# A change to a kernel

A Trainium2 kernel in raw Bass. Each change is traced through the code before it is run; then its result is given, and at the end why.

## The inputs

From the reference program:

~~~python
D_MODEL = 1024
BATCH = 1
SEQ = 1024
DEPTH = 1
D_CONV = D_MODEL // 2
D_ATTN = D_MODEL - D_CONV
D_MIX = D_CONV + D_ATTN
HEAD_DIM = 64
N_HEADS = D_ATTN // HEAD_DIM
CONV_GROUPS = D_CONV // HEAD_DIM
CONV_WIDTH = 3
ROPE_DIM = HEAD_DIM // 4
ROPE_THETA = 500000.0
N_IDX_HEADS = 8
IDX_DIM = 64
TOPK_MAX = 256
Q_BLOCK = 128
EPS = 1e-6
kernel_name = "hybrid_conv_dsa_parallel_heads"
SPLIT_SIZES = [D_CONV, D_CONV, D_CONV, D_CONV,
               D_ATTN, D_ATTN, D_ATTN, D_ATTN,
               N_IDX_HEADS * IDX_DIM, IDX_DIM, N_IDX_HEADS]
D_IN = sum(SPLIT_SIZES)
_drawn_inputs = setup_inputs
def setup_inputs(seed: int = 0) -> dict:
    key = jax.random.key(seed)
    ks = jax.random.split(key, 14)
    f32 = jnp.float32
    x = jax.random.normal(ks[0], (BATCH, SEQ, D_MODEL), f32)
    c = jax.random.normal(ks[1], (BATCH, D_MODEL), f32)
    offsets = jax.random.randint(ks[2], (BATCH, 1), 0, 1024, dtype=jnp.int32)
    positions = (jnp.arange(SEQ, dtype=jnp.int32)[None, :] + offsets).astype(jnp.int32)
    w_ada = jax.random.normal(ks[3], (D_MODEL, 3 * D_MODEL), f32) * (0.5 * D_MODEL ** -0.5)
    b_ada = jax.random.normal(ks[4], (3 * D_MODEL,), f32) * 0.1
    norm_in = 1.0 + 0.05 * jax.random.normal(ks[5], (D_MODEL,), f32)
    w_in = jax.random.normal(ks[6], (D_MODEL, D_IN), f32) * (D_MODEL ** -0.5)
    conv_w = jax.random.normal(ks[7], (CONV_WIDTH, D_CONV), f32) * (CONV_WIDTH ** -0.5)
    conv_b = jax.random.normal(ks[8], (D_CONV,), f32) * 0.02
    gn_conv = 1.0 + 0.05 * jax.random.normal(ks[9], (D_CONV,), f32)
    gn_attn = 1.0 + 0.05 * jax.random.normal(ks[10], (D_ATTN,), f32)
    w_out = jax.random.normal(ks[11], (D_MIX, D_MODEL), f32) * (D_MIX ** -0.5)
    norm_f = 1.0 + 0.05 * jax.random.normal(ks[12], (D_MODEL,), f32)
    return {"x": x, "c": c, "positions": positions, "w_ada": w_ada, "b_ada": b_ada,
            "norm_in": norm_in, "w_in": w_in, "conv_w": conv_w, "conv_b": conv_b,
            "gn_conv": gn_conv, "gn_attn": gn_attn, "w_out": w_out, "norm_f": norm_f}
def setup_inputs(seed=0):
    import zlib
    import numpy as np
    out = dict(_drawn_inputs(seed))
    spreads = {}
    factors = {'conv_b': 8.0, 'gn_conv': 7.071, 'gn_attn': 7.071}
    for name, (base, spread) in spreads.items():
        noise = np.random.default_rng([zlib.crc32(name.encode()), seed]).standard_normal(out[name].shape)
        drawn = base * np.exp(spread * noise) if base else spread * noise
        out[name] = __import__('jax').numpy.asarray(drawn.astype(out[name].dtype))
    for name, factor in factors.items():
        out[name] = (out[name] * factor).astype(out[name].dtype)
    return out
~~~

## The kernel

This version passes the check below. Parts that the changes do not touch are left out, as marked.

~~~python
from contextlib import ExitStack
import numpy as np
import concourse.bass as bass
from concourse import mybir
P = 128
D = 1024
S = 1024
KT = D // P
NB = S // P
HD = 64
NH = 8
NIH = 8
NT = 4
ROPE = 16
TOPK = 256
ROUND = 8
HALF = 512
# ... lines 18 to 33 left out
V_FREQ, V_SIGN, V_EPS, V_COLS = 56, 57, 58, 64
def two_pi_parts():
    left, parts = 2 * np.pi, []
    for _ in range(3):
        m, e = np.frexp(left)
# ... lines 39 to 46 stand in the diff
STARTS = {s: 512 * i for i, s in enumerate(("cb", "cc", "cu", "cz", "aq", "ak", "av", "az", "iq"))}
# ... lines 48 to 57 stand in the diff
        ("cu", 0): [("vt", 3)],
    }
    for t in range(NT):
        n = UNIT[("cz", t)] + 1
        after.setdefault(UNITS[n], []).append(("cn", t))
    out = []
    for n, u in enumerate(UNITS):
        out.append(("unit", n))
# ... lines 66 to 74 stand in the diff
HALVINGS = 10
# ... lines 76 to 84 left out
def build(nc, a):
    with ExitStack() as ctx:
        base = 16512
        used = [0]
        def at(name, shape, dt, kb):
            off = base + int(kb * 1024)
            assert off % 32 == 0
            return nc.alloc_sbuf_tensor_at(name, shape, dt, offset=off)
        def sem(name):
            return ctx.enter_context(nc.semaphore(name))
        arena = ctx.enter_context(nc.sbuf_tensor("arena", [P, 207 * 256], F32))
        hH = at("hH", [P, KT, S], F32R, 0)
        hL = at("hL", [P, KT, S], F32R, 32)
        wo = at("wo", [P, KT, D], F32, 32)
        raw = at("raw", [P, NRAW, KT, P], F32, 64)
        wH = at("wH", [P, 2, KT, P], F32R, 76)
        wL = at("wL", [P, 2, KT, P], F32R, 84)
        bias = at("bias", [P, 36 * P], BF16, 92)
        score = at("score", [P, 33 * P], F32, 93.5)
        identF = at("identF", [P, P], F32, 110)
# ... lines 105 to 112 left out
        lo, step, hi, cand, count, good, need, most = (srch[:, NI * k:NI * k + NI] for k in range(8))
# ... lines 114 to 124 left out
        xin = at("xin", [P, NB, D], F32, 113)
# ... lines 126 to 148 stand in the diff
        convc = at("convc", [P, S], F32, 145)
# ... lines 150 to 168 left out
        delta = at("delta", [16, NB], F32, 188)
# ... lines 170 to 179 stand in the diff
        normf = at("normf", [P, D], F32, 101)
        xe = at("xe", [P, 2, D], F32, 121)
        oe = at("oe", [P, 2, D], F32, 129)
        te = at("te", [P, 2, D], F32, 137)
# ... lines 184 to 194 stand in the diff
        s_ones = sem("s_ones"); s_csilu = sem("s_csilu"); s_sumsq = sem("s_sumsq")
# ... lines 196 to 199 left out
        s_red = sem("s_red"); s_trig = sem("s_trig"); s_tab = sem("s_tab")
        s_raw = [sem(f"s_raw{i}") for i in range(NRAW)]
# ... lines 202 to 210 stand in the diff
        s_range = sem("s_range"); s_halve = sem("s_halve"); s_count = sem("s_count"); s_need = sem("s_need")
# ... lines 212 to 217 left out
        s_stack = [sem(f"s_stack{i}") for i in range(2)]
# ... lines 219 to 226 left out
        s_gacc = sem("s_gacc"); s_gp = sem("s_gp"); s_grow = sem("s_grow"); s_gout = sem("s_gout")
        s_gate = sem("s_gate"); s_nf = sem("s_nf"); s_bg = sem("s_bg")
        s_yH = sem("s_yH"); s_yL = sem("s_yL"); s_op = sem("s_op"); s_og = sem("s_og")
        s_xe = [sem("s_xe0"), sem("s_xe1")]
        s_res = sem("s_res"); s_fsq = sem("s_fsq"); s_fv = sem("s_fv"); s_fs = sem("s_fs")
# ... lines 232 to 239 stand in the diff
        def bias_of(i):
            o = (i * (i + 1) // 2) * P
            return bias[:, o:o + (i + 1) * P]
        def rows(h):
            return slice(HD * (h % 2), HD * (h % 2) + HD)
# ... lines 245 to 251 left out
        SLOTS = []
# ... lines 253 to 260 left out
        SLOT_AT = {u: n for n, u in enumerate(SLOTS)}
        def prob_of(sb, b):
            o = sum(4 * sb + x + 1 for x in range(b)) * P
# ... lines 264 to 274 stand in the diff
            engine.tensor_tensor(hL[:, kt, :], xT[:, kt, :], hH[:, kt, :].bitcast(F32), ALU.subtract).then_inc(done, 1)
        block = ctx.enter_context(nc.Block())
        @block.sync
        def _(sp):
            sp.dma_start(vec[:], a["vecs"]).then_inc(s_const, 16)
            sp.dma_start(identF[:], a["ident_f"]).then_inc(s_const, 16)
            sp.dma_start(pairs[:], a["pairs"]).then_inc(s_const, 16)
            def load(n):
# ... lines 283 to 289 stand in the diff
            for kt in range(KT):
# ... lines 291 to 302 left out
            def load_gate(kt):
                if kt >= 4:
                    sp.wait_ge(s_gacc, kt - 3)
                sp.dma_start(gw[:, kt % 4, :], w_ada[kt, :, 2 * D:3 * D]).then_inc(s_gw[kt % 4], 16)
# ... lines 307 to 394 stand in the diff
                if h == 2:
                    for ct in range(KT):
                        sp.dma_start(wo[:, ct, :], a["w_out"][P * ct:P * ct + P, :]).then_inc(s_wo, 16)
            sp.wait_ge(s_tp, len(CH))
            sp.dma_start(normf[:], a["norm_f"].rearrange("(o n) -> o n", o=1).broadcast_to([P, D])).then_inc(s_nf, 16)
# ... lines 400 to 411 left out
        def _(pe):
            pe.wait_ge(s_const, 16 * 3)
            for kt in range(KT):
# ... lines 415 to 418 left out
                for t in range(NB):
                    mm = pe.transpose(two(2 * (kt % 4))[:, P * t:P * t + P], xin[:, t, P * kt:P * kt + P], identF[:])
                mm.then_inc(s_xtp, 1)
            pe.wait_ge(s_acc, KT)
            pe.wait_ge(s_ones, 1)
            pe.wait_ge(s_xt, KT)
            for j in range(2 * KT):
                mm = pe.matmul(ps[:, 0, j:j + 1], acc[:, P * j:P * j + P], onesF[:], start=(j == 0), stop=True,
# ... lines 427 to 433 stand in the diff
                    pe.wait_ge(s_evac, n - 1)
                if n == 0:
                    pe.wait_ge(s_h, 1)
# ... lines 437 to 444 stand in the diff
                            if kt in HL_POOL:
# ... lines 446 to 454 stand in the diff
                            scored += 1
                mm.then_inc(s_unit, 1)
            def index_scores(i, h):
                n = (i + 1) * P
# ... lines 459 to 475 stand in the diff
                    unit(n)
# ... lines 477 to 483 stand in the diff
                    pe.wait_ge(s_iw, 1)
                    for half in range(2):
                        mm = pe.matmul(ps[0:1, 4 + half, :], onesF[:], gacc[:, HALF * half:HALF * half + HALF], start=True, stop=True)
                    mm.then_inc(s_gp, 1)
                elif kind == "vt":
# ... lines 489 to 493 left out
                    for b in range(NB):
                        mm = pe.transpose(two(4 + 2 * (n % 2))[:, P * b:P * b + P], vst[:, n % 2, P * b:P * b + P], identF[:])
                    mm.then_inc(s_vt, 1)
                elif kind == "cn":
# ... lines 498 to 502 left out
                    for half in range(2):
                        mm = pe.matmul(ps[:, 4 + half, :], pairs[:], conv0[:, HALF * half:HALF * half + HALF], start=True, stop=True)
# ... lines 505 to 619 left out
        def _(act):
            A = nc.scalar.activation
# ... lines 622 to 629 left out
            A(rstd, sumsq, ACT.Sqrt).then_inc(s_std, 1)
            for kt in range(KT):
                act.wait_ge(s_xtp, kt + 1)
                A(xT[:, kt, :], two(2 * (kt % 4)), ACT.Copy).then_inc(s_xt, 1)
            def split_high(n):
# ... lines 635 to 642 stand in the diff
                act.wait_ge(s_h, kt + 1)
                A(hH[:, kt, :], xT[:, kt, :], ACT.Copy).then_inc(s_hH, 1)
            def evacuate(n):
                sec, t = UNITS[n]
# ... lines 647 to 660 stand in the diff
                elif sec == "cc":
# ... lines 662 to 665 left out
                    A(convc[:], src, ACT.Copy).then_inc(s_evac, 1)
                elif sec == "cu":
                    if t == 0:
                        act.wait_ge(s_vt, NT)
# ... lines 670 to 686 stand in the diff
                  scale=vec[:, V_CW + 8 + t:V_CW + 9 + t]).then_inc(s_cvt, 1)
                A(conv1[:], convs[:, 1:1 + S], ACT.Copy, scale=vec[:, V_CW + 4 + t:V_CW + 5 + t]).then_inc(s_cvt, 1)
                act.wait_ge(s_cvy, 2 * t + 1)
                A(conv1[:], convs[:, 0:S], ACT.Copy, scale=vec[:, V_CW + t:V_CW + 1 + t]).then_inc(s_cvt, 1)
# ... lines 691 to 693 left out
            A(tabS[:], ang[:], ACT.Sin).then_inc(s_trig, 1)
            A(turns[:], ang[:], ACT.Abs).then_inc(own_act, 1)
            act.wait_ge(s_red, 2)
            A(tabC[:], turns[:], ACT.Sin).then_inc(s_trig, 1)
# ... lines 698 to 714 stand in the diff
                        act.wait_ge(s_idx, u + 1)
                        if u >= 2:
# ... lines 717 to 724 stand in the diff
                    for g in range(2):
                        A(VV[:, :, 2 * n + g, HD * g:HD * g + HD], src[:, :, g, :], ACT.Copy).then_inc(s_vh, 1)
                    for g in range(2):
                        mm = A(vfull[:, :, 2 * n + g, HD - HD * g:2 * HD - HD * g], src[:, :, g, :], ACT.Copy)
                    mm.then_inc(s_v, 1)
                elif kind == "cn":
                    act.wait_ge(s_cvp, n + 1)
# ... lines 732 to 746 stand in the diff
# ... lines 747 to 749 left out
                A(prob_of(sb, i % 4), two(2 * (u % 2))[:, 0:(i + 1) * P], ACT.Exp, bias=nmx[:, u:u + 1], scale=-1.0,
# ... lines 751 to 824 left out
        def _(dve):
            v = nc.vector
            chain = [0]
            def link(ins):
                chain[0] += 1
                ins.then_inc(own_dve, 1)
                dve.wait_ge(own_dve, chain[0])
# ... lines 832 to 871 left out
            v.tensor_scalar(turns[:], turns[:], -1.0, float(np.pi / 2), ALU.mult, ALU.add).then_inc(s_red, 1)
# ... lines 873 to 884 stand in the diff
            wg = wsgn[:].rearrange("p b h -> p (b h)")
            link(v.tensor_scalar(wg, iwp, 0.0, 2.0, ALU.is_ge, ALU.mult))
            link(v.tensor_scalar(wg, wg, 1.0, None, ALU.subtract))
            v.scalar_tensor_tensor(wf, iwp, IDX_SCALE, wg, ALU.mult, ALU.mult).then_inc(s_iw, 1)
            def gate_sum(kt):
                dve.wait_ge(s_gw[kt % 4], 16 * (kt // 4 + 1))
                if kt == 0:
                    v.tensor_scalar(gacc[:], gw[:, 0, :], csilu[:, 0:1], None, ALU.mult).then_inc(s_gacc, 1)
                else:
# ... lines 894 to 914 stand in the diff
                    u = NIH * (i - 2) + h
# ... lines 916 to 918 left out
                    else:
                        dve.wait_ge(s_score, u)
                        v.scalar_tensor_tensor(score_of(i), relu[:, u % 2, 0:n], wsgn[:, i, h:h + 1], score_of(i),
                                               ALU.mult, ALU.add).then_inc(s_score, 1)
                b = i - IDX_BLOCKS[0]
# ... lines 924 to 929 stand in the diff
                link(v.tensor_scalar(step, step, 0.5, None, ALU.mult))
                link(v.memset(hi, -TAKEN))
                dve.wait_ge(s_caus, NI)
                with dve.Fori(0, HALVINGS):
                    v.tensor_tensor(cand, lo, step, ALU.add).then_inc(s_halve, 1)
# ... lines 935 to 967 left out
            def top_keys(i):
# ... lines 969 to 971 left out
                with dve.Fori(0, dve.value_load(rounds[0:1, b:b + 1], min_val=1, max_val=TOPK // ROUND)):
# ... lines 973 to 981 left out
# ... lines 982 to 988 stand in the diff
# ... lines 989 to 992 left out
            def row_max(u):
                i = u % NB
                dve.wait_ge(s_lg, u + 1)
                src = two(2 * (u % 2))[:, 0:(i + 1) * P]
# ... lines 997 to 1095 left out
        @block.gpsimd
# ... lines 1097 to 1105 stand in the diff
            for kt in HL_POOL:
                low_h(g, pool, kt, s_hLp)
# ... lines 1108 to 1119 stand in the diff
                        pool.wait_ge(s_cvt, 3 * t + 2)
                        g.tensor_tensor(conv0[:], conv0[:], conv1[:], ALU.add).then_inc(s_cvy, 1)
# ... lines 1122 to 1127 left out
                elif kind == "idx":
                    pool.wait_ge(s_score, NIH * (n - 1))
                    pool.wait_ge(s_range, 2 * (n - 1))
# ... lines 1131 to 1138 stand in the diff
                    g.tensor_tensor(convb[:], convb[:], conv1[:], ALU.mult).then_inc(own_pool, 1)
# ... lines 1140 to 1154 left out
                if kind == "vt":
                    for e in range(2):
                        pool.wait_ge(s_vh, 2 * n + e + 1)
                        pool.wait_ge(s_v, n + 1)
                        o = HD - HD * e
# ... lines 1160 to 1168 stand in the diff
                    z = ya[:, t, HALF * half:HALF * half + HALF]
                    if t:
                        pool.wait_ge(s_yn, t)
                    mm = g.tensor_tensor(ysq[half][:], z, z, ALU.mult)
                mm.then_inc(s_ysq, 1)
            def pair_scale(t):
                for half in range(2):
                    z = ya[:, t, HALF * half:HALF * half + HALF]
                    pool.wait_ge(s_yrs, 2 * t + half + 1)
                    mm = g.tensor_tensor(z, z, ysq[half][:], ALU.mult)
# ... lines 1179 to 1192 left out
INPUTS = ("x", "positions", "w_ada", "w_out", "norm_f", "b_gate", "w_ik", "w_units", "vecs", "ident_f",
          "pairs", "sel", "delta")
def kernel(x, c, positions, w_ada, b_ada, norm_in, w_in, conv_w, conv_b, gn_conv, gn_attn, w_out, norm_f):
    import concourse.bacc as bacc
    from concourse.bass_utils import run_bass_kernel_spmd
# ... lines 1198 to 1204 stand in the diff
    for at, v in ((V_C, c), (V_NORM, norm_in), (V_BSH, b_ada[:D]), (V_BSC, b_ada[D:2 * D]), (V_CW, conv_w),
                  (V_CB, conv_b), (V_GC, gn_conv), (V_GA, gn_attn)):
# ... lines 1207 to 1218 stand in the diff
        "sel": np.where(np.arange(16)[:, None] // NB == np.arange(P)[None, :] // HD, HD * EPS, 0.0).astype(np.float32),
        "delta": (np.arange(16)[:, None] % NB == np.arange(NB)[None, :]).astype(np.float32),
# ... lines 1221 to 1223 left out
    aps = {k: nc.dram_tensor("in_" + k, arrays["in_" + k].shape, mybir.dt.from_np(arrays["in_" + k].dtype),
                             kind="ExternalInput").ap() for k in INPUTS}
# ... lines 1226 to 1228 left out
~~~

## The check

Each version is built for the chip and then run in the instruction-level simulator with its race detector on. The run must end, and the outputs must be finite and agree with the reference within bounds. A version can fail by a data race, a semaphore race, a deadlock, NaN or inf, wrong values, a read of memory that it has not written, or a refusal by the build. The simulator fills memory that was never written with NaN and refuses most reads of bytes that still belong to an earlier tile.

## Change 1, to the kernel above

~~~diff
--- before.py
+++ after.py
@@ -39,8 +39,8 @@
         parts.append(float(np.round(m * 256) / 256 * 2.0 ** e))
         left -= parts[-1]
     return parts + [float(left)]
-UNITS = ([("ik", 0)] + [("aq", t) for t in range(NT)] + [("iq", t) for t in range(NT)]
-         + [("ak", t) for t in range(NT)] + [("av", t) for t in range(NT)]
+UNITS = ([("ik", 0)] + [("iq", t) for t in range(NT)] + [("aq", 0), ("ak", 0)]
+         + [("aq", t) for t in range(1, NT)] + [("ak", t) for t in range(1, NT)] + [("av", t) for t in range(NT)]
          + [(s, t) for t in range(NT) for s in ("cc", "cu", "cb", "cz")] + [("az", t) for t in range(NT)])
 NU = len(UNITS)
 UNIT = {u: n for n, u in enumerate(UNITS)}
@@ -48,10 +48,11 @@
 NRAW = 2
 def schedule():
     after = {
-        ("aq", 0): [("iwt", 0)],
-        ("aq", 3): [("gate", 0)],
-        ("ak", 2): [("idx", 2), ("idx", 3)],
-        ("ak", 3): [("idx", 4), ("idx", 5), ("idx", 6), ("idx", 7)],
+        ("iq", 0): [("iwt", 0)],
+        ("iq", 3): [("gate", 0)],
+        ("aq", 0): [("idx", 2), ("idx", 3)],
+        ("ak", 0): [("idx", 4), ("idx", 5)],
+        ("aq", 1): [("idx", 6), ("idx", 7)],
         ("av", 2): [("vt", 0)],
         ("av", 3): [("vt", 1)],
         ("cc", 0): [("vt", 2)],
@@ -66,9 +67,27 @@
         out += after.get(u, [])
     return out
 SCHEDULE = schedule()
-EARLY = UNIT[("av", 0)]
-SPLITS = {("unit", UNIT[("iq", 1)]): "aq", ("unit", UNIT[("ak", 1)]): "iq", ("unit", UNIT[("cc", 0)]): "ak"}
-SCORES_IN = {UNIT[("ak", 3)]: (2, 8), UNIT[("av", 0)]: (4, 0), UNIT[("av", 1)]: (6, 0)}
+TURNED = [u for u in UNITS if u[0] in ("iq", "aq", "ak")]
+TURN_AT = {u: m for m, u in enumerate(TURNED)}
+NR = HD - ROPE
+IQ0 = TOPK
+HIGHS = {}
+for _u in TURNED:
+    HIGHS.setdefault(UNITS[UNIT[_u] + 1] if _u[1] == 0 else _u, []).append(TURN_AT[_u])
+SPILLS = {}
+for _u in TURNED:
+    SPILLS.setdefault(UNIT[_u] + (3 if _u[1] == 0 else 2), []).append(TURN_AT[_u])
+def pieces(t):
+    out, j = [], P * (t - 1)
+    while j < P * t:
+        h, d = divmod(j, NR)
+        n = min(NR - d, P * t - j)
+        out.append((h, ROPE + d, j - P * (t - 1), n))
+        j += n
+    return out
+def spilled(m):
+    return 16 * sum(4 if TURNED[x][1] == 0 else 2 * len(pieces(TURNED[x][1])) for x in range(m % 2, m + 1, 2))
+SCORES_IN = {UNIT[("ak", 0)]: (2, 4), UNIT[("aq", 1)]: (4, 0), UNIT[("aq", 2)]: (6, 0)}
 HL_POOL = (2, 5)
 IDX_BLOCKS = range(TOPK // P, NB)
 NI = len(IDX_BLOCKS)
@@ -126,23 +145,23 @@
         xT = at("xT", [P, KT, S], F32, 145)
         wa = [at(f"wa{i}", [P, 2 * D], F32, kb) for i, kb in enumerate((177, 185, 93, 101))]
         acc = at("acc", [P, 2 * D], F32, 193)
-        iqs = at("iqs", [P, NIH, S], F32R, 113)
+        iqs = at("iqs", [P, NIH, S - IQ0], F32R, 113)
         iks1 = at("iks1", [P, S], F32R, 145)
         iks2 = at("iks2", [P, S], F32R, 149)
-        Taqk = at("Taqk", [P, NT, S], F32, 153)
-        Tiq = at("Tiq", [P, NT, S], F32, 93.5)
-        T = {"iq": Tiq, "aq": Taqk, "ak": Taqk}
-        cx = at("cx", [P, S], F32, 169)
-        cs = at("cs", [P, S], F32, 173)
+        T = [at(f"T{i}", [P, S], F32, kb) for i, kb in enumerate((153, 157))]
+        swap = at("swap", [P, S], F32, 161)
+        Tik = at("Tik", [P, S], F32, 165)
+        kiH = at("kiH", [P, S], F32R, 137)
+        kiL = at("kiL", [P, S], F32R, 141)
         tabC = at("tabC", [P, S], F32, 177)
         tabS = at("tabS", [P, S], F32, 181)
-        Tik = at("Tik", [P, S], F32, 185)
         hlH = [at(f"hlH{i}", [P, S], F32R, kb) for i, kb in enumerate((189, 72))]
         hlL = [at(f"hlL{i}", [P, S], F32R, kb) for i, kb in enumerate((193, 185))]
         relu = at("relu", [P, 2, S], F32, 197)
         posi = at("posi", [P, S], I32, 169)
         ang = at("ang", [P, S], F32, 173)
         turns = at("turns", [P, S], F32, 189)
+        swapk = at("swapk", [P, S], F32, 197)
         VV = at("VV", [P, NB, NH, 2 * HD], F32R, 113)
         vfull = at("vfull", [P, NB, NH, 2 * HD], F32, 113)
         vst = at("vst", [P, 2, S], F32, 145)
@@ -170,10 +189,10 @@
         dT = at("dT", [16, P], F32, 188.25)
         ya = at("ya", [P, NT, S], F32, 64)
         ysq = [at(f"ysq{i}", [P, HALF], F32, kb) for i, kb in enumerate((186, 205))]
-        gw = at("gw", [P, 4, D], F32, 113)
-        gacc = at("gacc", [P, D], F32, 129)
-        bgate = at("bgate", [1, D], F32, 133)
-        grow = at("grow", [1, D], F32, 137)
+        gw = at("gw", [P, 4, D], F32, 93.5)
+        gacc = at("gacc", [P, D], F32, 201)
+        bgate = at("bgate", [1, D], F32, 169)
+        grow = at("grow", [1, D], F32, 173)
         gate = at("gate", [P, D], F32, 106)
         yH = [at(f"yH{i}", [P, KT, P], F32R, kb) for i, kb in enumerate((145, 153, 161, 113))]
         yL = [at(f"yL{i}", [P, KT, P], F32R, kb) for i, kb in enumerate((149, 157, 165, 117))]
@@ -184,11 +203,9 @@
         ps = ctx.enter_context(nc.psum_tensor("ps", [P, 8, HALF], F32))
         def two(b):
             return ps[:, b:b + 2, :].rearrange("p b n -> p (b n)")
-        dx = nc.dram_tensor("rope_x", [3, NH, ROPE, S], F32).ap()
-        dp = nc.dram_tensor("rope_partner", [3, NH, ROPE, S], F32).ap()
-        dr = nc.dram_tensor("rope_rotated", [3, NH, ROPE, S], F32).ap()
+        diq = nc.dram_tensor("turned_iq", [2, NIH, ROPE, S - IQ0], F32).ap()
         dgate = nc.dram_tensor("gate_row", [D], F32).ap()
-        dqk = nc.dram_tensor("qk_halves", [2, 2, NT, P, S], F32).ap()
+        dqk = nc.dram_tensor("qk_halves", [2, 2, NH, HD, S], F32).ap()
         s_const = sem("s_const"); s_pos = sem("s_pos")
         s_x = [sem(f"s_x{t}") for t in range(NB)]
         s_wa = [sem(f"s_wa{i}") for i in range(4)]
@@ -202,9 +219,9 @@
         s_wH = sem("s_wH"); s_wL = sem("s_wL")
         s_unit = sem("s_unit"); s_evac = sem("s_evac")
         s_iwt = sem("s_iwt"); s_iw = sem("s_iw")
-        s_cx = sem("s_cx"); s_rot = sem("s_rot"); s_back = sem("s_back"); s_bounce = sem("s_bounce")
+        s_rot = sem("s_rot"); s_iqr = sem("s_iqr")
         s_kiH = sem("s_kiH"); s_kiL = sem("s_kiL"); s_kidup = sem("s_kidup")
-        s_splH = sem("s_splH"); s_splL = sem("s_splL")
+        s_splH = sem("s_splH"); s_splL = sem("s_splL"); s_splP = sem("s_splP")
         s_spill = [sem("s_spill0"), sem("s_spill1")]
         s_idx = sem("s_idx"); s_relu = sem("s_relu"); s_score = sem("s_score")
         s_caus = sem("s_caus"); s_round = sem("s_round"); s_mask = sem("s_mask")
@@ -232,8 +249,6 @@
         s_fin = sem("s_fin")
         s_out = [sem("s_out0"), sem("s_out1")]
         own_act = sem("own_act"); own_dve = sem("own_dve"); own_pool = sem("own_pool")
-        SECT = {"aq": 0, "iq": 1, "ak": 2}
-        NBOUNCE = 6
         def score_of(i):
             o = (i * (i + 1) // 2 - 3) * P
             return score[:, o:o + (i + 1) * P]
@@ -264,11 +279,17 @@
             return prob[sb][:, o:o + (4 * sb + b + 1) * P]
         def slot_bank(u):
             return 4 + SLOT_AT[u] % 2
-        def section_low(engine, waits, sec, t):
-            m = NT * SECT[sec] + t
+        def cols_of(m):
+            return slice(IQ0, S) if TURNED[m][0] == "iq" else slice(0, S)
+        def turned_low(engine, waits, m, done):
             waits.wait_ge(s_splH, m + 1)
-            engine.tensor_tensor(hlL[m % 2][:], T[sec][:, t, :], hlH[m % 2][:].bitcast(F32),
-                                 ALU.subtract).then_inc(s_splL, 1)
+            c = cols_of(m)
+            engine.tensor_tensor(hlL[m % 2][:, c], T[m % 2][:, c], hlH[m % 2][:, c].bitcast(F32), ALU.subtract).then_inc(done, 1)
+        def wait_low(waits, m):
+            if m < NT:
+                waits.wait_ge(s_splL, m + 1)
+            else:
+                waits.wait_ge(s_splP, m + 1 - NT)
         def low_h(engine, waits, kt, done):
             waits.wait_ge(s_h, kt + 1)
             waits.wait_ge(s_hH, kt + 1)
@@ -283,7 +304,7 @@
                 if NRAW <= n < NU + NRAW:
                     sp.wait_ge(s_wL, n - NRAW + 1)
                 if n == 0:
-                    sp.dma_start(raw[:, 0, :, 0:72], a["w_ik"]).then_inc(s_raw[0], 16)
+                    sp.dma_start(raw[:, 0, :, :], a["w_ik"]).then_inc(s_raw[0], 16)
                 else:
                     sp.dma_start(raw[:, n % NRAW, :, :], a["w_units"][n - 1]).then_inc(s_raw[n % NRAW], 16)
             w_ada = a["w_ada"].rearrange("(k p) n -> k p n", p=P)
@@ -307,88 +328,68 @@
             sp.wait_ge(s_xt, KT)
             for kt in range(4):
                 load_gate(kt)
-            sp.dma_start(bgate[:], a["b_gate"].rearrange("(o n) -> o n", o=1)).then_inc(s_bg, 16)
-            def rope_out(sec):
-                sp.wait_ge(s_evac, UNIT[(sec, NT - 1)] + 1)
-                k = SECT[sec]
-                for odd in range(2):
-                    b = HD * odd
-                    for (lo, n, dst, to) in ((0, 16, dx, 0), (0, 8, dp, 8), (8, 8, dp, 0)):
-                        sp.dma_start(dst[k, odd::2, to:to + n, :].rearrange("t r s -> r t s"),
-                                     T[sec][b + lo:b + lo + n, :, :]).then_inc(s_bounce, 16)
-                sp.wait_ge(s_bounce, 16 * NBOUNCE * (k + 1) + 32 * k)
-                sp.wait_ge(s_back, 16 if k == 0 else 16 + 32 * k)
-                sp.dma_start(cx[:], dx[k].rearrange("h r s -> (h r) s")).then_inc(s_cx, 16)
-                sp.dma_start(cs[:], dp[k].rearrange("h r s -> (h r) s")).then_inc(s_cx, 16)
-            def rope_back(sec):
-                k = SECT[sec]
-                sp.wait_ge(s_rot, k + 2)
-                sp.dma_start(dr[k].rearrange("h r s -> (h r) s"), cx[:]).then_inc(s_bounce, 32)
-                sp.wait_ge(s_bounce, (16 * NBOUNCE + 32) * (k + 1))
-                for odd in range(2):
-                    sp.dma_start(T[sec][HD * odd:HD * odd + ROPE, :, :],
-                                 dr[k, odd::2, :, :].rearrange("t r s -> r t s")).then_inc(s_back, 16)
-            def spill(sec):
-                for t in range(NT):
-                    m = NT * SECT[sec] + t
-                    sp.wait_ge(s_splH, m + 1)
-                    sp.wait_ge(s_splL, m + 1)
-                    for half, src in enumerate((hlH[m % 2], hlL[m % 2])):
-                        if sec == "iq":
-                            for odd in range(2):
-                                sp.dma_start(iqs[HD * half:HD * half + HD, 2 * t + odd, :].bitcast(F32),
-                                             src[HD * odd:HD * odd + HD, :].bitcast(F32)).then_inc(s_spill[m % 2], 16)
-                        else:
-                            sp.dma_start(dqk[("aq", "ak").index(sec), half, t], src[:].bitcast(F32)).then_inc(s_spill[m % 2], 32)
+            def spill(m):
+                sec, t = TURNED[m]
+                sp.wait_ge(s_splH, m + 1)
+                wait_low(sp, m)
+                for half, src in enumerate((hlH[m % 2][:].bitcast(F32), hlL[m % 2][:].bitcast(F32))):
+                    if t == 0:
+                        for g in range(2):
+                            rows = src[HD * g:HD * g + HD, cols_of(m)]
+                            if sec == "iq":
+                                dst = diq[half, :, 8 * g:8 * g + 8, :]
+                            else:
+                                dst = dqk[("aq", "ak").index(sec), half, :, 8 * g:8 * g + 8, :]
+                            sp.dma_start(dst, rows).then_inc(s_spill[m % 2], 16)
+                    else:
+                        for h, d, row, k in pieces(t):
+                            rows = src[row:row + k, cols_of(m)]
+                            if sec == "iq":
+                                dst = iqs[HD * half + d:HD * half + d + k, h, :].bitcast(F32)
+                            else:
+                                dst = dqk[("aq", "ak").index(sec), half, h, d:d + k, :]
+                            sp.dma_start(dst, rows).then_inc(s_spill[m % 2], 16)
             for kind, n in SCHEDULE:
                 if kind != "unit":
                     continue
                 if 1 <= n < NU - NRAW:
                     load(n + NRAW)
-                if UNITS[n] == ("aq", 0):
-                    sp.wait_ge(s_evac, 1)
-                    sp.wait_ge(s_tab, 1)
-                    sp.dma_start(cx[0:16, :], Tik[0:16, :]).then_inc(s_cx, 16)
-                    sp.dma_start(cs[0:8, :], Tik[8:16, :]).then_inc(s_cx, 16)
-                    sp.dma_start(cs[8:16, :], Tik[0:8, :]).then_inc(s_cx, 16)
-                    sp.wait_ge(s_rot, 1)
-                    sp.dma_start(Tik[0:16, :], cx[0:16, :]).then_inc(s_back, 16)
-                if UNITS[n] == ("aq", 1):
+                if UNITS[n] == ("iq", 1):
+                    for src, dst, ready in ((kiH, iks1, s_kiH), (kiL, iks2, s_kiL)):
+                        sp.wait_ge(ready, 1)
+                        for o in (0, HD):
+                            sp.dma_start(dst[o:o + 8, :].bitcast(F32), src[0:8, :].bitcast(F32)).then_inc(s_kidup, 16)
+                            sp.dma_start(dst[o + 8:o + HD, :].bitcast(F32), src[HD:HD + 56, :].bitcast(F32)).then_inc(s_kidup, 16)
+                if UNITS[n] == ("iq", 2):
+                    sp.wait_ge(s_trig, 2)
+                    sp.dma_start(bgate[:], a["b_gate"].rearrange("(o n) -> o n", o=1)).then_inc(s_bg, 16)
                     for kt in range(4, KT):
                         load_gate(kt)
-                if UNITS[n] == ("iq", 0):
+                for m in SPILLS.get(n, ()):
+                    spill(m)
+                if UNITS[n] == ("aq", 0):
+                    sp.wait_ge(s_spill[0], spilled(0))
+                    for half in range(2):
+                        sp.dma_start(iqs[HD * half:HD * half + ROPE, :, :].bitcast(F32),
+                                     diq[half].rearrange("h r s -> r h s")).then_inc(s_iqr, 16)
+                if UNITS[n] == ("aq", 1):
                     sp.wait_ge(s_grow, 1)
                     sp.dma_start(dgate.rearrange("(o n) -> o n", o=1), grow[:]).then_inc(s_gout, 16)
-                if UNITS[n] == ("aq", 2):
-                    sp.wait_ge(s_kiH, 1)
-                    sp.dma_start(iks1[HD:P, :].bitcast(F32), iks1[0:HD, :].bitcast(F32)).then_inc(s_kidup, 16)
-                    sp.wait_ge(s_kiL, 1)
-                    sp.dma_start(iks2[HD:P, :].bitcast(F32), iks2[0:HD, :].bitcast(F32)).then_inc(s_kidup, 16)
-                sec, t = UNITS[n]
-                if sec in SECT and t == NT - 1:
-                    rope_out(sec)
-                if UNITS[n] in (("iq", 0), ("ak", 0), ("av", 2)):
-                    rope_back({"iq": "aq", "ak": "iq", "av": "ak"}[sec])
-                if UNITS[n] == ("ak", 2):
-                    sp.wait_ge(s_gout, 16)
-                if UNITS[n] in (("iq", 2), ("ak", 2), ("cu", 0)):
-                    spill({"iq": "aq", "ak": "iq", "cu": "ak"}[sec])
             sp.wait_ge(s_cvn, NT)
             sp.wait_ge(s_mask, NI)
             sp.dma_start(gate[:], dgate.rearrange("(o n) -> o n", o=1).broadcast_to([P, D])).then_inc(s_gate, 16)
             for i in range(2):
-                sp.wait_ge(s_spill[i], 16 * (4 * 2 + 4 * 4))
+                sp.wait_ge(s_spill[i], spilled(len(TURNED) - 2 + i))
             for h in range(NH):
                 if h == 2:
                     sp.wait_ge(s_unit, NU)
                 if h >= 2:
                     sp.wait_ge(s_lg, NB * (h - 1))
-                t, r = h // 2, rows(h)
                 for i, dst in enumerate((qs, ks1, ks2)):
                     for half in range(2):
                         part = half if i == 0 else i - 1
                         sp.dma_start(dst[h % 2][HD * half:HD * half + HD, :].bitcast(F32),
-                                     dqk[min(i, 1), part, t, r, :]).then_inc(s_stack[h % 2], 16)
+                                     dqk[min(i, 1), part, h, :, :]).then_inc(s_stack[h % 2], 16)
                 if h == 0:
                     sp.dma_start(sel[:], a["sel"]).then_inc(s_delta, 16)
                     sp.dma_start(delta[:], a["delta"]).then_inc(s_delta, 16)
@@ -427,7 +428,7 @@
                                skip_group_check=True)
             mm.then_inc(s_modp, 1)
             def unit(n):
-                m = 72 if n == 0 else P
+                w = (S - IQ0) // 2 if UNITS[n][0] == "iq" else HALF
                 pe.wait_ge(s_wH, n + 1)
                 pe.wait_ge(s_wL, n + 1)
                 if n >= 2:
@@ -437,8 +438,8 @@
                 b, first = SCORES_IN.get(n, (0, 0))
                 scored = 0
                 for half in range(2):
-                    out = ps[0:m, 2 * (n % 2) + half, :]
-                    cols = slice(HALF * half, HALF * half + HALF)
+                    out = ps[:, 2 * (n % 2) + half, 0:w]
+                    cols = slice(S - w * (2 - half), S - w * (1 - half))
                     for kt in range(KT):
                         if n == 0 and half == 0:
                             pe.wait_ge(s_hH, kt + 1)
@@ -446,9 +447,9 @@
                                 pe.wait_ge(s_hLp, HL_POOL.index(kt) + 1)
                             else:
                                 pe.wait_ge(s_hL, kt + 1 - sum(k < kt for k in HL_POOL))
-                        pe.matmul(out, wH[:, n % 2, kt, 0:m], hH[:, kt, cols], start=(kt == 0), stop=False)
-                        pe.matmul(out, wH[:, n % 2, kt, 0:m], hL[:, kt, cols], start=False, stop=False)
-                        mm = pe.matmul(out, wL[:, n % 2, kt, 0:m], hH[:, kt, cols], start=False, stop=(kt == KT - 1))
+                        pe.matmul(out, wH[:, n % 2, kt, :], hH[:, kt, cols], start=(kt == 0), stop=False)
+                        pe.matmul(out, wH[:, n % 2, kt, :], hL[:, kt, cols], start=False, stop=False)
+                        mm = pe.matmul(out, wL[:, n % 2, kt, :], hH[:, kt, cols], start=False, stop=(kt == KT - 1))
                         at_step = KT * half + kt + 1
                         while b and at_step > first and scored * (2 * KT - first) < 2 * NIH * (at_step - first):
                             index_scores(b + scored // NIH, scored % NIH)
@@ -459,17 +460,19 @@
                 u = NIH * (i - 2) + h
                 if u == 0:
                     pe.wait_ge(s_grow, 1)
-                    pe.wait_ge(s_kidup, 32)
-                    pe.wait_ge(s_spill[0], 64 * 4)
-                    pe.wait_ge(s_spill[1], 64 * 4)
+                    pe.wait_ge(s_kidup, 16 * 8)
+                    pe.wait_ge(s_iqr, 32)
+                    pe.wait_ge(s_spill[0], spilled(2))
+                    pe.wait_ge(s_spill[1], spilled(3))
                     pe.wait_ge(s_iw, 1)
                 if u >= 2:
                     pe.wait_ge(s_relu, u - 1)
                 dst = two(4 + 2 * (u % 2))
                 for o in range(0, n, HALF):
                     e = min(n, o + HALF)
-                    pe.matmul(dst[:, o:e], iqs[:, h, P * i:P * i + P], iks1[:, o:e], start=True, stop=False)
-                    mm = pe.matmul(dst[:, o:e], iqs[:, h, P * i:P * i + P], iks2[:, o:e], start=False, stop=True)
+                    q = iqs[:, h, P * i - IQ0:P * i - IQ0 + P]
+                    pe.matmul(dst[:, o:e], q, iks1[:, o:e], start=True, stop=False)
+                    mm = pe.matmul(dst[:, o:e], q, iks2[:, o:e], start=False, stop=True)
                 mm.then_inc(s_idx, 1)
             for kind, n in SCHEDULE:
                 if kind == "unit":
@@ -477,7 +480,7 @@
                 elif kind == "iwt":
                     pe.wait_ge(s_evac, 1)
                     for b in range(NB):
-                        mm = pe.transpose(ps[:, 4, NIH * b:NIH * b + NIH], Tik[64:72, P * b:P * b + P], identF[64:72, 64:72])
+                        mm = pe.transpose(ps[:, 4, NIH * b:NIH * b + NIH], Tik[32:40, P * b:P * b + P], identF[32:40, 32:40])
                     mm.then_inc(s_iwt, 1)
                 elif kind == "gate":
                     pe.wait_ge(s_gacc, KT)
@@ -635,8 +638,7 @@
                 act.wait_ge(s_raw[n % NRAW], 16 * (n // NRAW + 1))
                 if n >= 2:
                     act.wait_ge(s_unit, n - 1)
-                m = 72 if n == 0 else P
-                A(wH[:, n % 2, :, 0:m], raw[:, n % NRAW, :, 0:m], ACT.Copy).then_inc(s_wH, 1)
+                A(wH[:, n % 2, :, :], raw[:, n % NRAW, :, :], ACT.Copy).then_inc(s_wH, 1)
             split_high(0)
             split_high(1)
             for kt in range(KT):
@@ -647,14 +649,31 @@
                 act.wait_ge(s_unit, n + 1)
                 src = two(2 * (n % 2))
                 if sec == "ik":
-                    A(Tik[0:72, :], src[0:72, :], ACT.Copy).then_inc(s_evac, 1)
-                elif sec in SECT:
-                    if sec == "ak" and t == 0:
-                        act.wait_ge(s_splL, NT)
-                    A(T[sec][:, t, :], src, ACT.Copy).then_inc(s_evac, 1)
+                    A(Tik[:], src, ACT.Copy)
+                    A(swapk[0:HD, :], src[HD:P, :], ACT.Copy)
+                    A(swapk[HD:P, :], src[0:HD, :], ACT.Copy).then_inc(s_evac, 1)
+                elif UNITS[n] in TURN_AT:
+                    m = TURN_AT[UNITS[n]]
+                    if m >= 2:
+                        wait_low(act, m - 2)
+                    out, halves = T[m % 2][:, cols_of(m)], src
+                    if sec == "iq":
+                        out = out.rearrange("p (b n) -> p b n", b=2)
+                        halves = ps[:, 2 * (n % 2):2 * (n % 2) + 2, 0:(S - IQ0) // 2]
+                    mm = A(out, halves, ACT.Copy)
+                    if t == 0:
+                        if sec != "iq":
+                            act.wait_ge(s_rot, 2 if sec == "aq" else 3)
+                        for g in range(2):
+                            out = swap[HD * g:HD * g + HD, cols_of(m)]
+                            if sec == "iq":
+                                out = out.rearrange("p (b n) -> p b n", b=2)
+                            mm = A(out, halves[HD - HD * g:P - HD * g], ACT.Copy)
+                    mm.then_inc(s_evac, 1)
                 elif sec == "av":
                     if t == 0:
                         act.wait_ge(s_idx, NIH * len(IDX_BLOCKS))
+                        act.wait_ge(s_gout, 16)
                     if t >= 2:
                         act.wait_ge(s_vt, t - 1)
                     A(vst[:, t % 2, :], src, ACT.Copy).then_inc(s_evac, 1)
@@ -670,17 +689,24 @@
                     A(convu[:], src, ACT.Copy).then_inc(s_evac, 1)
                 elif sec == "cb":
                     if t == 0:
-                        act.wait_ge(s_splL, 3 * NT)
+                        wait_low(act, len(TURNED) - 1)
                     else:
                         act.wait_ge(s_cvn, t)
                     A(convb[:], src, ACT.Copy).then_inc(s_evac, 1)
                 elif sec == "cz":
                     if t == 0:
-                        act.wait_ge(s_spill[0], 16 * 24)
-                        act.wait_ge(s_spill[1], 16 * 24)
+                        for i in range(2):
+                            act.wait_ge(s_spill[i], spilled(len(TURNED) - 2 + i))
                     A(yconv[:, t, :], src, ACT.Silu).then_inc(s_evac, 1)
                 elif sec == "az":
                     A(azs[:, t, :], src, ACT.Silu).then_inc(s_evac, 1)
+            def turned_high(m):
+                if TURNED[m][1] == 0:
+                    act.wait_ge(s_rot, 2 + ("iq", "aq", "ak").index(TURNED[m][0]))
+                if m >= 2:
+                    act.wait_ge(s_spill[m % 2], spilled(m - 2))
+                c = cols_of(m)
+                A(hlH[m % 2][:, c], T[m % 2][:, c], ACT.Copy).then_inc(s_splH, 1)
             def taps(t):
                 act.wait_ge(s_cvs, t + 1)
                 A(conv0[:], convs[:, 2:2 + S], ACT.Identity, bias=vec[:, V_CB + t:V_CB + t + 1],
@@ -698,17 +724,19 @@
             for kind, n in SCHEDULE[1:]:
                 if kind == "unit":
                     evacuate(n)
-                    if n + 2 < NU and n != EARLY:
+                    if n + 2 < NU:
                         split_high(n + 2)
+                    if UNITS[n] == ("iq", 0):
+                        act.wait_ge(s_rot, 1)
+                        A(kiH[:], Tik[:], ACT.Copy).then_inc(s_kiH, 1)
+                    for m in HIGHS.get(UNITS[n], ()):
+                        turned_high(m)
                     sec, t = UNITS[n]
                     if sec == "cb":
                         taps(t)
                     if sec == "cz":
                         act.wait_ge(s_cvy, 2 * t + 2)
                         A(conv0[:], convb[:], ACT.Square).then_inc(s_cvq, 1)
-                    if UNITS[n] == ("aq", 1):
-                        act.wait_ge(s_back, 16)
-                        A(iks1[0:HD, :], Tik[0:HD, :], ACT.Copy).then_inc(s_kiH, 1)
                 elif kind == "idx":
                     for h in range(NIH):
                         u = NIH * (n - 2) + h
@@ -717,8 +745,6 @@
                             act.wait_ge(s_score, u - 1)
                         w = (n + 1) * P
                         A(relu[:, u % 2, 0:w], two(4 + 2 * (u % 2))[:, 0:w], ACT.Relu, scale=wabs[:, n, h:h + 1]).then_inc(s_relu, 1)
-                    if n == 5:
-                        split_high(EARLY + 2)
                 elif kind == "vt":
                     act.wait_ge(s_vt, n + 1)
                     src = two(4 + 2 * (n % 2)).rearrange("p (b g d) -> p b g d", b=NB, g=2)
@@ -732,15 +758,6 @@
                     A(conv1[:], two(4), ACT.Ln, scale=1.0 / HD, bias=vec[:, V_EPS:V_EPS + 1]).then_inc(s_cvd, 1)
                     act.wait_ge(s_cvd, n + 1)
                     A(conv1[:], conv1[:], ACT.Exp, scale=-0.5).then_inc(s_cvr, 1)
-                if (kind, n) in SPLITS:
-                    sec = SPLITS[(kind, n)]
-                    for t in range(NT):
-                        m = NT * SECT[sec] + t
-                        if t == 0:
-                            act.wait_ge(s_back, 16 + 32 * (SECT[sec] + 1))
-                        if m >= 2:
-                            act.wait_ge(s_spill[m % 2], 64 * (m // 2))
-                        A(hlH[m % 2][:], T[sec][:, t, :], ACT.Copy).then_inc(s_splH, 1)
             def weights(u):
                 h, i = u // NB, u % NB
                 sb = i // 4
@@ -873,12 +890,18 @@
             dve.wait_ge(s_trig, 2)
             v.tensor_scalar(tabS[:], tabS[:], vec[:, V_SIGN:V_SIGN + 1], None, ALU.mult).then_inc(s_tab, 1)
             dve.wait_ge(s_tab, 1)
-            def rotate(k, n, count):
-                dve.wait_ge(s_cx, count)
-                v.tensor_tensor(cx[0:n, :], cx[0:n, :], tabC[0:n, :], ALU.mult)
-                link(v.tensor_tensor(cs[0:n, :], cs[0:n, :], tabS[0:n, :], ALU.mult))
-                v.tensor_tensor(cx[0:n, :], cx[0:n, :], cs[0:n, :], ALU.add).then_inc(s_rot, 1)
-            rotate(0, ROPE, 48)
+            def rotate(m):
+                sec = TURNED[m][0]
+                c = cols_of(m)
+                dve.wait_ge(s_evac, UNIT[TURNED[m]] + 1)
+                v.tensor_tensor(T[m % 2][:, c], T[m % 2][:, c], tabC[:, c], ALU.mult)
+                link(v.tensor_tensor(swap[:, c], swap[:, c], tabS[:, c], ALU.mult))
+                v.tensor_tensor(T[m % 2][:, c], T[m % 2][:, c], swap[:, c], ALU.add).then_inc(s_rot, 1)
+            dve.wait_ge(s_evac, 1)
+            v.tensor_tensor(turns[0:72, :], Tik[0:72, :], tabC[0:72, :], ALU.mult)
+            link(v.tensor_tensor(swapk[0:72, :], swapk[0:72, :], tabS[0:72, :], ALU.mult))
+            v.tensor_tensor(Tik[0:8, :], turns[0:8, :], swapk[0:8, :], ALU.add)
+            v.tensor_tensor(Tik[HD:HD + 8, :], turns[HD:HD + 8, :], swapk[HD:HD + 8, :], ALU.add).then_inc(s_rot, 1)
             dve.wait_ge(s_iwt, 1)
             iwp = ps[:, 4, 0:NB * NIH]
             wf = wabs[:].rearrange("p b h -> p (b h)")
@@ -894,21 +917,22 @@
                     dve.wait_ge(s_gacc, kt)
                     v.scalar_tensor_tensor(gacc[:], gw[:, kt % 4, :], csilu[:, kt:kt + 1], gacc[:], ALU.mult, ALU.add).then_inc(s_gacc, 1)
             dve.wait_ge(s_kiH, 1)
-            v.tensor_tensor(iks2[0:HD, :], Tik[0:HD, :], iks1[0:HD, :].bitcast(F32), ALU.subtract).then_inc(s_kiL, 1)
-            for kt in range(KT):
+            v.tensor_tensor(kiL[:], Tik[:], kiH[:].bitcast(F32), ALU.subtract).then_inc(s_kiL, 1)
+            rotate(TURN_AT[("iq", 0)])
+            turned_low(v, dve, 0, s_splL)
+            for kt in range(4):
                 gate_sum(kt)
+            turned_low(v, dve, 1, s_splL)
+            for kt in range(4, KT):
+                gate_sum(kt)
+            turned_low(v, dve, 2, s_splL)
+            turned_low(v, dve, 3, s_splL)
             dve.wait_ge(s_gp, 1)
             dve.wait_ge(s_bg, 16)
             v.tensor_tensor(grow[:], ps[0:1, 4:6, :].rearrange("p b n -> p (b n)"), bgate[:], ALU.add).then_inc(s_grow, 1)
-            rotate(1, P, 48 + 32)
-            dve.wait_ge(s_kiL, 1)
-            for t in range(NT):
-                section_low(v, dve, "aq", t)
-            rotate(2, P, 48 + 64)
-            for t in range(NT):
-                section_low(v, dve, "iq", t)
+            rotate(TURN_AT[("aq", 0)])
             dve.wait_ge(s_iw, 1)
-            dve.wait_ge(s_splL, 2 * NT)
+            dve.wait_ge(s_splL, NT)
             for i in IDX_BLOCKS:
                 n = (i + 1) * P
                 for h in range(NIH):
@@ -924,6 +948,8 @@
                 dve.wait_ge(s_score, NIH * (b + 1))
                 v.tensor_reduce(lo[:, b:b + 1], score_of(i), mybir.AxisListType.X, ALU.min).then_inc(s_range, 1)
                 v.tensor_reduce(step[:, b:b + 1], score_of(i), mybir.AxisListType.X, ALU.max).then_inc(s_range, 1)
+                if i == 3:
+                    rotate(TURN_AT[("ak", 0)])
             def find_threshold():
                 dve.wait_ge(s_range, 2 * NI)
                 link(v.tensor_tensor(step, step, lo, ALU.subtract))
@@ -982,7 +1008,6 @@
                     dve.wait_ge(s_round, 6)
                     dve.sem_clear(s_round)
                 v.tensor_scalar(bias_of(i), sc, TAKEN, -BIG, ALU.not_equal, ALU.mult).then_inc(s_mask, 1)
-            rotate(3, P, 48 + 96)
             dve.wait_ge(s_ones, 1 + ROUND)
             find_threshold()
             take_above()
@@ -1097,9 +1122,8 @@
         def _(pool):
             g = nc.gpsimd
             def split_low(n):
-                m = 72 if n == 0 else P
                 pool.wait_ge(s_wH, n + 1)
-                g.tensor_tensor(wL[:, n % 2, :, 0:m], raw[:, n % NRAW, :, 0:m], wH[:, n % 2, :, 0:m].bitcast(F32),
+                g.tensor_tensor(wL[:, n % 2, :, :], raw[:, n % NRAW, :, :], wH[:, n % 2, :, :].bitcast(F32),
                                 ALU.subtract).then_inc(s_wL, 1)
             split_low(0)
             split_low(1)
@@ -1108,12 +1132,15 @@
             for kind, n in SCHEDULE:
                 if kind == "unit":
                     sec, t = UNITS[n]
-                    if sec != "cb" and n + 2 < NU and n != EARLY:
+                    if sec != "cb" and n + 2 < NU:
                         split_low(n + 2)
+                    for m in HIGHS.get(UNITS[n], ()):
+                        if m >= NT:
+                            turned_low(g, pool, m, s_splP)
                     if sec == "cb":
                         pool.wait_ge(s_evac, UNIT[("cu", t)] + 1)
                         if t == 0:
-                            pool.wait_ge(s_splL, 3 * NT)
+                            wait_low(pool, len(TURNED) - 1)
                             g.memset(convs[:, 0:2], 0.0).then_inc(s_pad, 1)
                         g.tensor_tensor(convs[:, 2:2 + S], convc[:], convu[:], ALU.mult).then_inc(s_cvs, 1)
                         split_low(n + 2)
@@ -1131,8 +1158,6 @@
                     d = score_of(n)[:, P * n:P * n + P]
                     g.affine_select(out=d, in_=d, compare_op=ALU.is_ge, fill=FUTURE, base=0, pattern=[[-1, P]],
                                     channel_multiplier=1).then_inc(s_caus, 1)
-                    if n == 5:
-                        split_low(EARLY + 2)
                 elif kind == "cn":
                     pool.wait_ge(s_cvr, n + 1)
                     pool.wait_ge(s_cvy, 2 * n + 2)
@@ -1160,9 +1185,6 @@
                         mm = g.tensor_tensor(VV[:, :, 2 * n + e, o:o + HD], vfull[:, :, 2 * n + e, o:o + HD],
                                              VV[:, :, 2 * n + e, HD - o:2 * HD - o].bitcast(F32), ALU.subtract)
                     mm.then_inc(s_vv, 1)
-                if SPLITS.get((kind, n)) == "ak":
-                    for t in range(NT):
-                        section_low(g, pool, SPLITS[(kind, n)], t)
             def pair_square(t):
                 pool.wait_ge(s_o, 4 * (t + 1))
                 for half in range(2):
@@ -1198,7 +1220,16 @@
     def columns(v):
         return np.asarray(v).reshape(-1, P).T
     w_in = np.asarray(w_in)
-    tiles = np.stack([w_in[:, STARTS[s] + P * t:STARTS[s] + P * t + P] for s, t in UNITS[1:]])
+    head = np.arange(NH)[:, None] * HD
+    first = np.concatenate([(head + r + np.arange(8)).reshape(-1) for r in (0, 8)])
+    rest = (head + ROPE + np.arange(NR)).reshape(-1)
+    turned = np.concatenate([first, rest])
+    plain = np.arange(NH * HD)
+    tiles = np.stack([w_in[:, STARTS[s] + (turned if (s, t) in TURN_AT else plain)[P * t:P * t + P]] for s, t in UNITS[1:]])
+    w_ik = np.zeros((D, P), np.float32)
+    w_ik[:, 0:8] = w_in[:, 4608:4616]
+    w_ik[:, HD:HD + 56] = w_in[:, 4616:4672]
+    w_ik[:, 32:40] = w_in[:, 4672:4680]
     freq = np.float32(500000.0) ** (-np.arange(ROPE // 2, dtype=np.float32) / np.float32(ROPE // 2))
     row = np.arange(P) % ROPE
     vecs = np.zeros((P, V_COLS), np.float32)
@@ -1207,12 +1238,12 @@
         v = columns(v)
         vecs[:, at:at + v.shape[1]] = v
     vecs[:, V_FREQ] = freq[row % (ROPE // 2)]
-    vecs[:, V_SIGN] = np.where(row < ROPE // 2, -1.0, 1.0)
+    vecs[:, V_SIGN] = np.where(np.arange(P) < HD, -1.0, 1.0)
     vecs[:, V_EPS] = EPS
     group = np.arange(P) // HD
     arrays = {
         "x": x, "positions": positions, "w_ada": w_ada, "w_out": w_out, "norm_f": norm_f, "b_gate": b_ada[2 * D:],
-        "w_ik": w_in[:, 4608:4680].reshape(KT, P, 72).transpose(1, 0, 2),
+        "w_ik": w_ik.reshape(KT, P, P).transpose(1, 0, 2),
         "w_units": tiles.reshape(NU - 1, KT, P, P).transpose(0, 2, 1, 3),
         "vecs": vecs, "ident_f": np.eye(P, dtype=np.float32),
         "pairs": (group[:, None] == group[None, :]).astype(np.float32),
~~~

### Trace

1. Hunks in order.
 - `UNITS` and `schedule` are reordered: ik0, iq0-3, aq0, ak0, aq1-3, ak1-3, av.
 - `TURNED`, `HIGHS`, `SPILLS`, `pieces` and `spilled` are new; `SCORES_IN` changes.
 - Buffers: `iqs`, two `T`, `swap`, `kiH`, `kiL` and `swapk` are new or resized; `Tik`, `gw`, `gacc`, `bgate` and `grow` move.
 - DRAM: the rope buffers go, `diq` comes, `dqk` is reshaped.
 - Semaphores: `s_cx`, `s_back` and `s_bounce` go; `s_iqr` and `s_splP` come.
 - SP spills by piece. PE makes iq units 768 columns wide and moves the index scores. ACT evacuates with a partition swap. DVE rotates in place. Pool takes the low parts from m=4.
 - The host permutes the weights and the sign column.

2. Does the permutation agree with the rotation? Tile 0 has row 8h+j for dims 0-7 and row 64+8h+j for dims 8-15. The frequency index is p%8, and the sign is -1 below row 64. `swap` takes rows 64-127 into 0-63 and the reverse. That gives x1 cos - x2 sin and x2 cos + x1 sin. For ik, columns 0:8 and 64:120 hold dims 0-7 and 8-63, and 32:40 hold the weights. The kidup copies place `src[0:8]` and `src[HD:HD+56]` at o and o+8, so 64 rows in model order. The zero columns make every row of `Tik` finite. It agrees.

3. Are pieces complete? NR=48: t=1 gives heads 0 (48), 1 (48), 2 (32); t=2 gives 2 (16), 3, 4, 5 (16); t=3 gives 5 (32), 6, 7. Counts are 3, 4, 3 and the rows sum to 384. Rows 16-63 of each half of `iqs` come from these and rows 0-15 from `diq`, so all 128 partitions are written. The tile 0 DMA writes an [8,8,n] destination from [64,n]: the element counts and the order h, then j, agree. Whether the builder accepts unequal dimension lists is not printed, and the Trainium skill does not say.

4. iq width: w=384, so columns are 256:640 and 640:1024, in two banks of 384 fp32 each. The 3-D evacuation view is 2x384 over 768. `q` subtracts IQ0, so block 2 reads 0:128 and block 7 reads 640:768. In bounds.

5. Space overlaps. `iqs` is 24 KiB, 113-137; `kiH` 137, `kiL` 141, `iks1` 145, `iks2` 149, `T` 153/157, `swap` 161, `Tik` 165. They sit over xin and xT. PE unit 0 waits all of `s_hL`/`s_hLp`, so writers after it follow every xT read. `turns` (189) and `hlH[0]` overlap: DVE reads `turns` before `s_rot` 1, and ACT waits `s_rot` 2. `swapk` (197) is dead before relu. `gacc` (201) lies under `relu[1]`; the matmul reading it precedes `s_gp`, `s_grow`, then scoring. `bgate` waits `s_trig` 2, after posi is used. `grow` is protected from later writers by the new `s_gout` wait in the av branch.

6. `gw` is now 93.5-109.5, over `wa[2]` (93-101) and `wa[3]` (101-109). Does `sp.wait_ge(s_xt, KT)` order the last accumulation reads? `s_xt` follows the PE transposes, whose own waits are left out; PE waits `s_acc` only after them. Pool's printed start has no accumulation, so the left-out DVE lines are where it would stand, with the scaling of x possibly there too. If accumulation precedes that scaling on the in-order DVE queue, the chain closes. The deciding lines are left out; this stays an exposure, not a found fault.

7. Spill semaphores. SP at aq0 issues spill(2) and then waits `s_spill[0]` >= `spilled(0)` = 64. Can increments of m=2 meet it? spill(2) needs `s_splH` 3, which ACT gives in `turned_high(2)` after its own wait for 64. So m=0 had landed. Likewise high(4) waits `spilled(2)` = 192 and high(5) waits `spilled(3)` = 16*(6+6) = 192, so PE's waits are exact. Last trip: m=10 gives 16*(4+8+4+6+6+8) = 576 and m=11 is the last odd. `s_kidup` is 8 DMAs, 128; `s_iqr` is 2, 32.

8. T and swap reuse. Evacuating m=2 waits `s_splL` 1; m=6 waits `s_splP` 1; both follow the high copy. `swap` for aq waits `s_rot` 2, for ak 3. The rotations count ik 1, iq 2, aq 3, ak 4, and `turned_high` waits 2, 3, 4. DVE alone increments it.

9. Deadlock, early part. ACT evacuates iq1, then high(0) waits rot 2; DVE's rotation waits for `s_evac` 2, and its `s_iwt` and `s_kiH` waits before that are met by then. DVE low(0), gate sums 0-3, then low(1). SP at iq2 loads gates 4-7 on gacc 1-4, then at iq3 spills 0 and 1. ACT high(2) waits spill 0: SP's load(6) needs `s_wL` 5, from Pool at iq1, whose `s_wH` 5 follows evac(2). It moves.

10. Middle. ACT idx2 waits PE unit 6 (ak0), which needs wH 7 and wL 7, made after unit 4, and spill(3), issued by SP at unit 6. The load(8) before it needs wL 7 from Pool at unit 4. The loop rate 12*scored < 16*(step-4) emits exactly 16 scores. DVE does blocks 2 and 3, then waits `s_evac` 7, which ACT gives after idx3 and before idx4. PE unit 7 needs wL 8, made before Pool's idx2. ACT at aq1 waits `s_splP` 1, given by Pool at ak0, and high(6) waits spill(4), at SP unit 8; its load(10) needs wL 9, also given by Pool at ak0. No cycle.

11. Last trip: ak3 is unit 12, spilled at unit 14, high(11) waits `spilled(9)`, issued at unit 12. cb0 waits the last Pool low, and cz0 waits 576 and the odd total.

12. Operands. PE reads `Tik[32:40]` with `identF[32:40]`, both starting at partition 32. DVE adds at 64:72 take both inputs from one quadrant. The two-input Pool operations are SBUF only. The ACT copies crossing 64 partitions read PSUM and write fp32. DVE writes `Tik[0:8]` and `Tik[64:72]` while PE may read 32:40, which are disjoint. Legal.

13. Weighing: no printed line fails. The riskiest new access is the `gw` load over `wa[2]`/`wa[3]`, which rests on unseen DVE order. Among printed ones it is the reuse of `hlH`/`hlL`, closed by `act.wait_ge(s_spill[m % 2], spilled(m - 2))`. A pass is forecast, with a data race as the main alternative.

Verdict before the run: it passes the check (chance of passing: 70 in 100).

### Result

The version failed with a data race.

~~~text
RaceCondition: Single-core race (core 0)
READ(T1_79) without proper synchronization with prior op WRITE(T1_79) which is Activation instruction #41, but this READ is only synchronized with Activation instructions through #40.
Prior Instruction I-4285 : ACT Activation wait:S[s_unit]>=3 out=[dt.float32@T1_79_set+256:[[1024, 128], [1, 768]]] in=[dt.float32@ps_set:[[4096, 128], [512, 2], [1, 384]], 0, 1, 0] func=ActivationFunctionType.Copy  update:S[s_evac]++1
Current Instruction I-4291 : ACT Activation out=[dt.float32r@hlH1_87_set+256:[[1024, 128], [1, 768]]] in=[dt.float32@T1_79_set+256:[[1024, 128], [1, 768]], 0, 1, 0] func=ActivationFunctionType.Copy  update:S[s_splH]++1
~~~

## Trying a fix

The message names two ACT instructions. I-4285, Activation #41, is the evacuation of iq1: `s_unit` >= 3 gives n=2, and it writes `T1` in columns 256 to 1023 and raises `s_evac`. I-4291 is `turned_high(1)`, which reads that range into `hlH1`, while ACT is synchronized only through its own #40. `HIGHS` puts m=1 in the unit that evacuates it. `turned_high` waits `s_rot` only for t=0, where DVE's rotation itself waited for the evacuation; for t=1 to 3 nothing waits for the write. The removed `SPLITS` loop waited `s_back` before its copies. A repair must supply the evacuation's completion. `s_evac` at `UNIT[TURNED[m]] + 1`, 3 here, is exact, and one branch in `turned_high` mends all nine such tiles; `kiH` already waits `s_rot`.

~~~diff
--- before.py
+++ after.py
@@ -704,4 +704,6 @@
                 if TURNED[m][1] == 0:
                     act.wait_ge(s_rot, 2 + ("iq", "aq", "ak").index(TURNED[m][0]))
+                else:
+                    act.wait_ge(s_evac, UNIT[TURNED[m]] + 1)
                 if m >= 2:
                     act.wait_ge(s_spill[m % 2], spilled(m - 2))
~~~

Each unit raises `s_evac` once, on ACT's last evacuation copy, so the wait covers `T` before `hlH` reads it. The evacuation stands earlier on ACT and needs nothing from the waiting copy, so no deadlock is added, and no count or buffer moves. The remaining risk is a second fault past iq1: the spill pieces, the `s_splP` handover, the scores, or late buffers whose placement is left out. The printed waits there recount cleanly, so a pass is likelier than not. Chance of passing: 77 in 100.

The patched version passed the check.

The run confirms the cause: with the added wait the check passes, though the patched version was not run on a chip. The patch cures the fault. For each tile with t above 0 the wait asks for that tile's own evacuation and no later one, so no part of the change is lost. It gives up only the overlap of that evacuation with the copy. The same wait could stand before the call `turned_high(m)` in the ACT schedule loop.

## Why change 1 failed

The message shows that program order on ACT does not order a read after ACT's own earlier write; a wait or an explicit drain must.

In the earlier kernel the t == 0 wait on `s_back` protected the whole section: SP issued those DMAs only after `s_evac` for its last tile.

Chip harm is unclear. The Trainium skill's VectorE page measured stale reads, a ScalarE accumulator case included, but one intervening DVE op removed them. In the reported pair two activations intervene; for m=2 only the copy of `split_high(5)` does.

The trace in hindsight. Step 8 left the gap, though its counts hold. It says "`turned_high` waits 2, 3, 4" and checks only the reuse of `T` and `swap`. Those `s_rot` waits sit under `if TURNED[m][1] == 0`, so they cover only m=0, 4 and 5. The step tested the next write against the old read, never the read against its own write. Tracing m=1 through both `evacuate` and `turned_high` would have shown the gap. Step 1 listed the removal of `s_back`, but no later step asked which order went with it.

Step 13's "no printed line fails" is therefore false. The `gw` exposure of step 6 was left open, not found as a fault. The patched version has the same `gw` lines, and its simulator pass reports no race there. The recounted spill totals of step 7, 192 and 576, hold.

To carry over. When a producer and its consumer share an engine's queue and a change drops the wait that stood between them, check for each branch of the consumer that it waits on the producer's completion increment, on a later compute increment of that engine, or on an increment that a chain of waits orders after it, or that an explicit drain stands between, for the tiles without the special case too.
